# A change to a kernel

A Trainium2 kernel in Tile for eight cores. Each change is traced through the code before it is run; then its result is given, and at the end why.

## The inputs

From the reference program:

~~~python
D_MODEL = 1024
BATCH = 1
SEQ = 512
DEPTH = 2
N_MIXERS = 2
N_A = (DEPTH + 1) // 2
N_B = DEPTH // 2
D_RNN = 1280
LRU_BLOCKS = 16
LRU_BLOCK_W = D_RNN // LRU_BLOCKS
LRU_C = 8.0
LRU_CONV_W = 4
ATTN_GROUPS = ((128, 1), (512, 4), (2048, 16))
N_GROUPS = len(ATTN_GROUPS)
N_HEADS = 16
HEAD_DIM = D_MODEL // N_HEADS
D_ATTN = N_HEADS * HEAD_DIM
D_FF = 2816
FF_CONV_W = 3
LN_EPS = 1e-5
DN_ALPHA = (2 * DEPTH) ** 0.25
DN_BETA = (8 * DEPTH) ** -0.25
NEG = -1e30
kernel_name = "hybrid_rglru_dilated_attn_encoder"
_drawn_inputs = setup_float32
def setup_float32(seed: int = 0) -> dict:
    key = jax.random.key(0)
    ks = jax.random.split(key, 20)
    f32 = jnp.float32
    nrm = lambda k, shape, scale: jax.random.normal(k, shape, f32) * scale
    u = jax.random.uniform(ks[9], (N_A, 2, D_RNN), f32, 0.9, 0.999)
    a0 = u ** (1.0 / LRU_C)
    return {
        "x": jax.random.normal(ks[0], (BATCH, SEQ, D_MODEL), f32),
        "ln_g": 1.0 + nrm(ks[1], (DEPTH, 2, D_MODEL), 0.02),
        "ln_b": nrm(ks[2], (DEPTH, 2, D_MODEL), 0.02),
        "rg_w_in": nrm(ks[3], (N_A, D_MODEL, 2 * D_RNN), D_MODEL ** -0.5),
        "rg_conv_w": nrm(ks[4], (N_A, LRU_CONV_W, D_RNN), LRU_CONV_W ** -0.5),
        "rg_conv_b": nrm(ks[5], (N_A, D_RNN), 0.01),
        "rg_w_a": nrm(ks[6], (N_A, 2, LRU_BLOCKS, LRU_BLOCK_W, LRU_BLOCK_W), LRU_BLOCK_W ** -0.5),
        "rg_b_a": nrm(ks[7], (N_A, 2, D_RNN), 0.01),
        "rg_w_x": nrm(ks[8], (N_A, 2, LRU_BLOCKS, LRU_BLOCK_W, LRU_BLOCK_W), LRU_BLOCK_W ** -0.5),
        "rg_b_x": nrm(ks[10], (N_A, 2, D_RNN), 0.01),
        "rg_lam": jnp.log(a0) - jnp.log1p(-a0),
        "rg_w_out": nrm(ks[11], (N_A, D_RNN, D_MODEL), DN_BETA * D_RNN ** -0.5),
        "at_w_qkv": nrm(ks[12], (N_B, D_MODEL, N_GROUPS * 3 * D_ATTN), D_MODEL ** -0.5),
        "at_w_o": nrm(ks[13], (N_B, D_ATTN, D_MODEL), DN_BETA * D_ATTN ** -0.5),
        "ff_w_up": nrm(ks[14], (DEPTH, D_MODEL, 2 * D_FF), D_MODEL ** -0.5),
        "ff_conv_w": nrm(ks[15], (DEPTH, FF_CONV_W, D_FF), FF_CONV_W ** -0.5),
        "ff_conv_b": nrm(ks[16], (DEPTH, D_FF), 0.01),
        "ff_w_down": nrm(ks[17], (DEPTH, D_FF, D_MODEL), DN_BETA * D_FF ** -0.5),
    }
def setup_float32(seed=0):
    import zlib
    import numpy as np
    out = dict(_drawn_inputs(seed))
    spreads = {}
    factors = {'rg_conv_b': 2.672, 'rg_b_a': 64.0, 'rg_b_x': 64.0, 'ff_conv_b': 8.0}
    for name, (base, spread) in spreads.items():
        noise = np.random.default_rng([zlib.crc32(name.encode()), seed]).standard_normal(out[name].shape)
        drawn = base * np.exp(spread * noise) if base else spread * noise
        out[name] = __import__('jax').numpy.asarray(drawn.astype(out[name].dtype))
    for name, factor in factors.items():
        out[name] = (out[name] * factor).astype(out[name].dtype)
    return out
def setup_inputs():
    return {k: jnp.asarray(v).astype(jnp.bfloat16) for k, v in setup_float32(0).items()}
~~~

## The kernel

This version passes the check below. Parts that the changes do not touch are left out, as marked.

~~~python
import numpy as np
from concourse import mybir
import concourse.bass as bass
AF = mybir.ActivationFunctionType
ALU = mybir.AluOpType
AX = mybir.AxisListType
BF = mybir.dt.bfloat16
F32 = mybir.dt.float32
ALPHA = 4.0 ** 0.25
EPS = 1e-5
BIG = 1e30
NH = 2
M = 64 // NH
NQ = 128 // M
CW = 1024 // NQ
HS = 512 // NH
TW = (128, 128, 96)
def input_shard_spec():
    a = ("core_a", "core_b", "hbm")
    return {
        "rg_conv_w": (None, None, a),
        "rg_conv_b": (None, a),
# ... lines 23 to 30 left out
def _tables():
# ... lines 32 to 34 left out
    d0 = np.abs(p[:, None] - (c[None, :] - 64)).astype(np.float64)
    d0 = np.where(d0 <= 64, d0, BIG)
    d0f = d0.copy()
    d0f[:, :64] = BIG
    d0l = d0.copy()
    d0l[:, 192:] = BIG
    a = np.abs(p[:, None] - p[None, :])
    d1 = np.where(a <= 64, 4.0 * a, BIG)
    d2 = np.where(a % 4 == 0, 4.0 * a, BIG)
    b16 = np.concatenate([d0f, d0, d0l, d1, d2], axis=1)
    sl = np.exp2(-8.0 * np.arange(1, 17, dtype=np.float32) / 16).astype(np.float32)
    import ml_dtypes
    hi = (-8.0 * sl).astype(ml_dtypes.bfloat16).astype(np.float32)
    lo = (-8.0 * sl - hi).astype(np.float32)
    sc = np.zeros((8, 128, 4), np.float32)
    for r in range(8):
        sc[r, :, 0], sc[r, :, 1] = hi[2 * r], lo[2 * r]
        sc[r, :, 2], sc[r, :, 3] = hi[2 * r + 1], lo[2 * r + 1]
    return b16.astype(ml_dtypes.bfloat16), pm.astype(np.float32), sc
def kernel(tc, ins, outs):
    nc = tc.nc
    V, A, P, T, SY = nc.vector, nc.scalar, nc.gpsimd, nc.tensor, nc.sync
    b16_np, pm_np, sc_np = _tables()
    NB16 = b16_np.shape[1]
    b16_d = nc.inline_tensor(b16_np, name="tb16")
# ... lines 60 to 67 left out
    with cst as cp, big as bp, work as wp, psm as pm, psz as pz, pst as pt:
# ... lines 69 to 73 left out
        xr = xp.tile([128, 4, 1024], BF, name="xr")
        xsrc = ins["x"][0].rearrange("(t p) d -> p t d", p=128)
        wrm = cp.tile([128, 256], BF, name="wrm")
        V.memset(wrm[:], 0.0)
        identt = cp.tile([128, 128], BF, name="ident")
        P.memset(identt[:], 0.0)
        P.affine_select(out=identt[:], in_=identt[:], compare_op=ALU.not_equal, fill=1.0, base=0,
                        pattern=[[-1, 128]], channel_multiplier=1)
        ident = identt[:]
        tin = pt.tile([128, 512], F32, name="tin")
        def gate(inst, on):
            tc.add_manual_dep(inst.ins, on.ins.name,
                              mybir.DependencyInfo(mybir.DependencyClass.Sync, mybir.DependencyReason.DATA), reason="pacing")
        def order(inst, on):
            tc.add_manual_dep(inst.ins, on.ins.name,
                              mybir.DependencyInfo(mybir.DependencyClass.NoSync, mybir.DependencyReason.DATA), reason="order")
        def warm(n, src=None):
            for _ in range(n):
                w = wrm if src is None else src
                k = w.shape[0]
                T.matmul(tin[:, 256:512], lhsT=wrm[0:k, 0:128], rhs=w[:, 0:256], start=False, stop=True, skip_group_check=True)
        for t in range(4):
            SY.dma_start(out=xr[:, t, :], in_=xsrc[:, t, :])
        win = rp.tile([128, 8, 2, 160], BF, name="win")
# ... lines 98 to 102 left out
        wA = rp.tile([128, 2, 2, 160], BF, name="wA")
        wB = rp.tile([32, 2, 2, 160], BF, name="wB")
        P.memset(wA[:], 0.0)
        P.memset(wB[:, :, :, 0:80], 0.0)
        for gi, nm in enumerate(("rg_w_a", "rg_w_x")):
# ... lines 108 to 111 left out
        prg = cp.tile([11, 192], BF, name="prg")
        A.dma_start(out=prg[0:4, 0:160], in_=ins["rg_conv_w"][0])
        A.dma_start(out=prg[4:5, 0:160], in_=ins["rg_conv_b"][:, :])
        A.dma_start(out=prg[5:7, 0:160], in_=ins["rg_b_a"][0])
        A.dma_start(out=prg[7:9, 0:160], in_=ins["rg_b_x"][0])
        A.dma_start(out=prg[9:11, 0:160], in_=ins["rg_lam"][0])
        pff = cp.tile([8, 352], BF, name="pff")
        A.dma_start(out=pff[0:6, :], in_=ins["ff_conv_w"].rearrange("l k c -> (l k) c"))
        A.dma_start(out=pff[6:8, :], in_=ins["ff_conv_b"][:, :])
        pmt = cp.tile([128, 128], F32, name="pmt")
        A.dma_start(out=pmt[:], in_=pm_d[:])
        scs = cp.tile([128, 4], F32, name="scs")
        SY.dma_start(out=scs[:], in_=sc_d[bass.ds(pid, 1)].rearrange("r p c -> (r p) c"))
        wout = []
        for b in range(2):
            w = bp.tile([128, 8, 1024], BF, name=f"wout{b}", tag="w16")
# ... lines 128 to 130 left out
        grow = cp.tile([128, 4, CW], BF, name="grow")
        brow = cp.tile([128, 4, CW], BF, name="brow")
# ... lines 133 to 136 left out
        xot = cp.tile([128, NH, CW], BF, name="xot")
# ... lines 138 to 144 left out
        dsr = [ins["ff_w_down"][l].rearrange("(r c) n -> c r n", c=352) for l in range(2)]
        def load(out, src, on):
            dm = SY.dma_start(out=out, in_=src)
            if on is not None:
                gate(dm, on)
        def load_up(l, on=None):
            w = cp.tile([128, 8, 2, 352], BF, name=f"wup{l}", tag="wup")
            for g in (1, 0):
                load(w[:, :, g, :], usr[l][:, :, g, bass.ds(pid * 352, 352)], on)
            wup.append(w)
        def load_dn(l, t, hf, on=None):
            if hf == 0:
                wdn[l].append(bp.tile([128, 8, 1024], BF, name=f"wdn{l}{t}", tag="w16"))
            w = wdn[l][t]
            load(w[0:TW[t], hf * 4:hf * 4 + 4, :], dsr[l][t * 128:t * 128 + TW[t], hf * 4:hf * 4 + 4, :], on)
# ... lines 160 to 164 left out
        tb = cp.tile([128, NB16], BF, name="tb")
        d0f, d0, d0l = tb[:, 0:256], tb[:, 256:512], tb[:, 512:768]
        d1 = tb[:, 768:896].unsqueeze(1).broadcast_to([128, 4, 128])
        d2 = tb[:, 896:1024].unsqueeze(1).broadcast_to([128, 4, 128])
        ones = cp.tile([1, 128], BF, name="ones")
        P.memset(ones[:], 1.0)
        epsr = cp.tile([128, 2], F32, name="epsr")
        P.memset(epsr[:, 0:1], 0.0)
        P.memset(epsr[:, 1:2], EPS)
        def ctile(shape, name, dt=BF):
            return cp.tile(shape, dt, name=name)
        xT = [[ctile([128, 8, HS], f"xT{s}_{h}") for h in range(NH)] for s in range(2)]
        xT.append(xT[0])
        yR = [ctile([128, 8, 2, M], f"yR{h}") for h in range(NH)]
# ... lines 179 to 193 left out
        def tr_ps():
            return pm.tile([128, 1024], BF, name="trp", tag="mm")
        xT0 = rp.tile([128, 8, 512], BF, name="xT0")
# ... lines 197 to 204 left out
        prt = cp.tile([128, 2, 16], F32, name="prt")
        V.tensor_copy(prg[:, 160:192], prg[:, 128:160])
        pp = tr_ps()
# ... lines 208 to 211 left out
        pu3 = cp.tile([128, 3, 3], F32, name="pu3")
# ... lines 213 to 217 left out
        hb = cp.tile([128, 3, 2], F32, name="hb")
        kk = cp.tile([128, 3], F32, name="kk")
        nkk = cp.tile([128, 3], F32, name="nkk")
        V.tensor_scalar(out=nkk[:], in0=pu3[:, :, 2], scalar1=-1.0, scalar2=0.0, op0=ALU.mult, op1=ALU.add)
        A.activation(out=kk[:], in_=nkk[:], func=AF.Softplus)
        V.tensor_scalar(out=nkk[:], in0=kk[:], scalar1=4.0, scalar2=0.0, op0=ALU.mult, op1=ALU.add)
        V.tensor_scalar(out=kk[:], in0=kk[:], scalar1=-4.0, scalar2=0.0, op0=ALU.mult, op1=ALU.add)
        V.tensor_scalar(out=hb[:], in0=pu3[:, :, 0:2], scalar1=0.5, scalar2=0.0, op0=ALU.mult, op1=ALU.add)
        dgA = rp.tile([128, 4, 128], BF, name="dgA")
        dgB = rp.tile([32, 4, 32], BF, name="dgB")
        for k in range(4):
            V.tensor_scalar(out=dgA[:, k, :], in0=ident, scalar1=prt[:, 0, k:k + 1], scalar2=0.0, op0=ALU.mult, op1=ALU.add)
            V.tensor_scalar(out=dgB[:, k, :], in0=ident[0:32, 0:32], scalar1=prt[0:32, 1, k:k + 1], scalar2=0.0,
                            op0=ALU.mult, op1=ALU.add)
        sd = cp.tile([128, 4, 128], BF, name="sd")
        for j in range(4):
            P.tensor_scalar(out=sd[:, j, :], in0=ident, scalar1=scs[:, j:j + 1], scalar2=0.0, op0=ALU.mult, op1=ALU.add)
        mhalf = cp.tile([128, 1], F32, name="mhalf")
        P.memset(mhalf[:], -0.5)
        res = []
        for h in range(NH):
            r0 = cp.tile([128, CW], BF, name=f"res0_{h}")
            P.tensor_scalar(out=r0[:], in0=xo[h], scalar1=ALPHA, scalar2=0.0, op0=ALU.mult, op1=ALU.add)
            res.append(r0)
        def mmtile():
            return pm.tile([128, 512], F32, name="mmt", tag="mm")
        with tc.collective(replica_groups=[list(range(8))], shared_outs=shared, sems=8 * NH) as cc, \
                tc.manual_schedule(engines={mybir.EngineType.PE, mybir.EngineType.SP}):
            sems = list(cc.sems)
            def a2a(dst, src, pat):
                s = sems.pop()
                inc = cc.remote_dma_broadcast_einops(dst[:], src[:], remote_sem=s, rearrange=pat)
                cc.wait_inc(s, inc, acquire=[dst[:]])
            def allg(dst, src, pat):
                s = sems.pop()
                inc = cc.remote_dma_broadcast_einops(dst, src, remote_sem=s, repeat=pat)
                cc.wait_inc(s, inc, acquire=[dst])
            fft = cp.tile([128, 3, 8], F32, name="fft")
            def param_prep():
                pp = tr_ps()
                for t in range(3):
                    T.transpose(pp[0:TW[t], t * 8:t * 8 + 8], pff[:, t * 128:t * 128 + TW[t]], ident[0:8, 0:8])
                V.tensor_copy(fft[:, 0:2, :], pp[:, 0:16].rearrange("p (b c) -> p b c", b=2))
                V.tensor_copy(fft[0:96, 2, :], pp[0:96, 16:24])
            rtp_cm = tc.sbuf_pool(name="rtp", bufs=1, reuse_waits="tile")
            rtp = rtp_cm.__enter__()
            def inproj(ps, g, c0, n):
                for k in range(8):
                    T.matmul(ps, lhsT=win[:, k, g, c0:c0 + n], rhs=xT0[:, k, :], start=(k == 0), stop=(k == 7))
            urs = []
            for c0, n in ((0, 128), (128, 32)):
                pu = mmtile()
                inproj(pu[0:n, :], 1, c0, n)
                ur = rtp.tile([n, 516], BF, name=f"ur{c0}")
# ... lines 272 to 278 left out
            uA = rtp.tile([128, 512], BF, name="uA")
# ... lines 280 to 286 left out
            uB = rtp.tile([64, 512], BF, name="uB")
            V.tensor_scalar(out=uB[:], in0=pc[0:64, :], scalar1=prt[0:64, 1, 4:5], scalar2=0.0, op0=ALU.add, op1=ALU.add)
            us = (uA, uA, uB)
            NP = (128, 128, 64)
            def gates(u, gi):
                ps = mmtile()
                if u < 2:
                    T.matmul(ps[:], lhsT=wA[:, gi, u, 0:128], rhs=uA[:], start=True, stop=False)
                    T.matmul(ps[:], lhsT=wB[:, gi, u, 0:128], rhs=uB[0:32, :], start=False, stop=True)
                else:
                    T.matmul(ps[0:32, :], lhsT=wA[:, gi, 0, 128:160], rhs=uA[:], start=True, stop=False)
                    T.matmul(ps[0:32, :], lhsT=wB[:, gi, 0, 128:160], rhs=uB[0:32, :], start=False, stop=True)
                    T.matmul(ps[32:64, :], lhsT=wA[:, gi, 1, 128:160], rhs=uA[:, ::-1], start=True, stop=False, tile_position=(0, 32))
                    T.matmul(ps[32:64, :], lhsT=wB[:, gi, 1, 128:160], rhs=uB[0:32, ::-1], start=False, stop=True, tile_position=(0, 32))
                return ps
            aas, qs, ius = [], [], []
            for u in range(3):
                n = NP[u]
                pa, px = gates(u, 0), gates(u, 1)
                t1 = rtp.tile([128, 512], F32, name=f"ta{u}", tag="ta", bufs=2)
                A.activation(out=t1[0:n], in_=pa[0:n, :], func=AF.Tanh, scale=0.5, bias=hb[0:n, u, 0:1])
                t2 = rtp.tile([128, 512], BF, name=f"ti{u}", tag="ti", bufs=2)
                A.activation(out=t2[0:n], in_=px[0:n, :], func=AF.Tanh, scale=0.5, bias=hb[0:n, u, 1:2])
                a_ = rtp.tile([n, 512], F32, name=f"aa{u}")
                A.activation(out=a_[:], in_=t1[0:n], func=AF.Exp, scale=kk[0:n, u:u + 1], bias=kk[0:n, u:u + 1])
                th_ = rtp.tile([128, 512], BF, name=f"th{u}", tag="th", bufs=2)
                A.activation(out=th_[0:n], in_=t1[0:n], func=AF.Tanh, scale=nkk[0:n, u:u + 1], bias=nkk[0:n, u:u + 1])
                a2_ = rtp.tile([128, 512], BF, name=f"a2{u}", tag="a2", bufs=2)
                P.tensor_tensor(out=a2_[0:n], in0=a_[:], in1=a_[:], op=ALU.mult)
                q_ = rtp.tile([n, 512], BF, name=f"q{u}")
                V.scalar_tensor_tensor(out=q_[:], in0=a2_[0:n], scalar=1.0, in1=th_[0:n], op0=ALU.add, op1=ALU.mult)
                iu = rtp.tile([n, 512], BF, name=f"iu{u}")
# ... lines 319 to 323 left out
            for b, (c0, n) in enumerate(((0, 128), (128, 32))):
                pg = pz.tile([128, 512], F32, name="z", tag="z")
# ... lines 326 to 330 left out
            for b, n in enumerate((128, 32)):
                g = rtp.tile([n, 512], BF, name=f"gl{b}")
# ... lines 333 to 335 left out
            for u in range(3):
                V.tensor_tensor(out=ius[u][:], in0=ius[u][:], in1=qs[u][:], op=ALU.mult)
                t = rtp.tile([NP[u], 512], BF, name=f"hs{u}")
# ... lines 339 to 343 left out
            hB = rtp.tile([32, 512], BF, name="hB")
# ... lines 345 to 353 left out
            warm(8)
            warm(1, src=hs[2])
            warm(12)
            rtp_cm.__exit__(None, None, None)
            rgp_cm.__exit__(None, None, None)
            def proj(z, lts, rhs_fn, rs, firsts):
                T.matmul(z[:, 0:CW], lhsT=ident, rhs=rs[:], start=True, stop=False, skip_group_check=True)
                n = len(lts)
                for j, lt in enumerate(lts):
                    for q in range(NQ):
                        m = T.matmul(z[q * M:(q + 1) * M, 0:CW], lhsT=lt, rhs=rhs_fn(j, q), start=False, stop=(j == n - 1),
                                     tile_position=(0, q * M), skip_group_check=True)
                        if not firsts:
                            firsts.append(m)
                    yield
            def lnorm(h, z, s):
                bs = wp.tile([128, 6], F32, name="bs")
                st = wp.tile([128, 2], F32, name="st")
# ... lines 372 to 377 left out
                ms = wp.tile([128, 2], F32, name="ms")
                V.tensor_tensor(out=ms[:], in0=pstat[:, 0:2], in1=epsr[:], op=ALU.add)
                var = wp.tile([128, 1], F32, name="var")
                V.scalar_tensor_tensor(out=var[:], in0=ms[:, 0:1], scalar=ms[:, 0:1], in1=ms[:, 1:2], op0=ALU.mult, op1=ALU.subtract)
                V.tensor_scalar(out=var[:], in0=var[:], scalar1=-1.0, scalar2=EPS, op0=ALU.mult, op1=ALU.max)
                rstd = wp.tile([128, 1], F32, name="rstd")
                P.tensor_tensor(out=rstd[:], in0=var[:], in1=mhalf[:], op=ALU.pow)
                zg = wp.tile([128, CW], F32, name="zg")
                V.scalar_tensor_tensor(out=zg[:], in0=z[:, 0:CW], scalar=ms[:, 0:1], in1=grow[:, s, :], op0=ALU.subtract, op1=ALU.mult)
                xn = fS[h] if s == 3 else wp.tile([128, CW], BF, name="xn")
# ... lines 388 to 403 left out
                rn = cp.tile([128, CW], BF, name=f"res{s + 1}_{h}", tag=f"res_{h}", bufs=2)
# ... lines 405 to 407 left out
            def run(g, n=1000):
                for _ in range(n):
                    if next(g, g) is g:
                        return
            def mix(lts, rhs_fn, s, b1, b2, hook=None):
                zs = [pz.tile([128, 512], F32, name=f"z{s}{h}", tag="z") for h in range(NH)]
                f0, f1 = [], []
                run(proj(zs[0], lts[0], rhs_fn, res[0], f0))
                if hook:
                    hook("dnA", f0[0])
                l0 = lnorm(0, zs[0], s)
                next(l0)
                p1 = proj(zs[1], lts[1], rhs_fn, res[1], f1)
                run(p1, b1)
                next(l0)
                run(p1, b2)
                run(l0)
                run(p1)
                if hook:
                    hook("dnB", f1[0])
                l1 = lnorm(1, zs[1], s)
                next(l1)
                warm(3)
                next(l1)
                warm(9)
                run(l1)
                if s < 3:
                    warm(10)
            def hook_rg(at, on):
                if at == "dnA":
                    load_dn(0, 1, 1, on)
                    load_dn(0, 2, 0, on)
            mix([[yR[h][0:(128, 32)[b], r, b, :] for r in range(8) for b in range(2)] for h in range(NH)],
                lambda j, q: wout[j % 2][0:(128, 32)[j % 2], j // 2, q * CW:(q + 1) * CW], 0, 3, 5, hook_rg)
            def ffn(l, s, hook):
                xin = xT[s]
                gsb = [cp.tile([128, 516], BF, name=f"gsb{l}_{t}", tag=f"gsb{t}") for t in range(3)]
                for t in range(3):
                    P.memset(gsb[t][:, 0:2], 0.0)
                    P.memset(gsb[t][:, 514:516], 0.0)
                def up(h):
                    pss = []
                    for t in range(3):
                        w = TW[t]
                        ps = mmtile()
                        for g in (1, 0):
                            for k in range(8):
                                m = T.matmul(ps[0:w, g * 256:(g + 1) * 256], lhsT=wup[l][:, k, g, t * 128:t * 128 + w],
                                             rhs=xin[h][:, k, :], start=(k == 0), stop=(k == 7))
                                if t == 0 and g == 1 and k == 0:
                                    hook("up" + "AB"[h], m)
                        A.copy(gsb[t][0:w, 2 + h * HS:2 + (h + 1) * HS], ps[0:w, 256:512])
                        pss.append(ps)
                    return pss
                def act(h, pss):
                    for t in range(3):
                        w, ps, gs = TW[t], pss[t], gsb[t]
                        c0 = 2 + h * HS
                        acc = wp.tile([128, HS], F32, name="acc")
                        A.activation(out=acc[0:w], in_=ps[0:w, 256:512], func=AF.Identity,
                                     scale=fft[0:w, t, l * 3 + 1:l * 3 + 2], bias=fft[0:w, t, 6 + l:7 + l])
                        V.scalar_tensor_tensor(out=acc[0:w], in0=gs[0:w, c0 - 1:c0 - 1 + HS], scalar=fft[0:w, t, l * 3:l * 3 + 1],
                                               in1=acc[0:w], op0=ALU.mult, op1=ALU.add)
                        V.scalar_tensor_tensor(out=acc[0:w], in0=gs[0:w, c0 + 1:c0 + 1 + HS], scalar=fft[0:w, t, l * 3 + 2:l * 3 + 3],
                                               in1=acc[0:w], op0=ALU.mult, op1=ALU.add)
                        ge = wp.tile([128, HS], BF, name="ge")
                        A.activation(out=ge[0:w], in_=acc[0:w], func=AF.Gelu_apprx_tanh)
                        V.tensor_tensor(out=hS[l][h][0:w, :, t, :], in0=ps[0:w, 0:256].rearrange("p (s i) -> p s i", s=8),
                                        in1=ge[0:w].rearrange("p (s i) -> p s i", s=8), op=ALU.mult)
                    a2a(hR[l][h], hS[l][h], "R p S t n -> S p R t n")
                psA = up(0)
                for t in range(3):
                    w = TW[t]
                    ph = tin[:, 8 + t:9 + t]
                    for k in range(8):
                        T.matmul(ph[0:w, 0:1], lhsT=wup[l][:, k, 1, t * 128:t * 128 + w],
                                 rhs=xin[1][:, k, 0:1], start=(k == 0), stop=(k == 7))
                    V.tensor_copy(gsb[t][0:w, 2 + HS:3 + HS], ph[0:w, 0:1])
                act(0, psA)
                psB = up(1)
                act(1, psB)
                warm(6)
                mix([[hR[l][h][0:TW[t], r, t, :] for r in range(8) for t in range(3)] for h in range(NH)],
                    lambda j, q: wdn[l][j % 3][0:TW[j % 3], j // 3, q * CW:(q + 1) * CW], 2 * l + 1, 0, 12, hook)
            atp_cm = tc.sbuf_pool(name="atp", bufs=1, reuse_waits="tile")
            ap_ = atp_cm.__enter__()
            wqkv = ap_.tile([128, 8, 9, 128], BF, name="wqkv")
            qsrc = ins["at_w_qkv"][0].rearrange("(k p) (j c) -> p k j c", p=128, j=9)
            def load_qkv(js, on):
                for j in js:
                    load(wqkv[:, :, j, :], qsrc[:, :, j, bass.ds(pid * 128, 128)], on)
            wo = bp.tile([128, 8, 1024], BF, name="wo", tag="w16")
            osrc = ins["at_w_o"][0].rearrange("(r p) n -> p r n", p=128)
            def hook0(at, on):
                if at == "upA":
                    load_dn(0, 2, 1, on)
                    load_qkv((0,), on)
                elif at == "upB":
                    load_qkv((1, 3, 4), on)
                elif at == "dnA":
                    load_qkv((6,), on)
                else:
                    load_qkv((7, 2), on)
            def hook1(at, on):
                if at == "upA":
                    load_dn(1, 2, 1, on)
# ... lines 514 to 516 left out
            def qk_mm(g, which, h):
                if h == 0:
                    qk[g, which] = mmtile()
                for k in range(8):
                    m = T.matmul(qk[g, which][:, h * HS:(h + 1) * HS], lhsT=wqkv[:, k, g * 3 + which, :], rhs=x2[h][:, k, :],
                                 start=(k == 0), stop=(k == 7))
                return m
            def qk_ev(g, which):
                ps = qk[g, which]
                t = ap_.tile([128, 512], BF, name=f"qk{g}{which}")
                if g == 0:
                    o_ap, i_ap = t[:], ps[:]
                else:
                    o_ap = t[:].rearrange("p (r a) -> p a r", r=4)
                    i_ap = ps[:].rearrange("p (a r) -> p a r", r=4)
                qk[g, which] = t
                return V.tensor_copy(o_ap, i_ap) if which else A.copy(o_ap, i_ap)
            first4 = [(0, 0), (0, 1), (1, 0), (1, 1)]
            for i, (g, w) in enumerate(first4):
                m = qk_mm(g, w, 0)
                if i == 0:
                    load_qkv((5, 8), m)
                    load(tb[:], b16_d[:], m)
            x2c = ap_.tile([128, 8, 512], BF, name="x2c")
            pl = None
            for i, (g, w) in enumerate(first4):
# ... lines 543 to 550 left out
                ev = qk_ev(g, w)
# ... lines 552 to 561 left out
            va = ap_.tile([128, 12, 4, 64], BF, name="va")
            P.memset(va[:, :, 1:3, :], 1.0)
            def values(j):
                ps = pz.tile([128, 512], F32, name=f"v{j}", tag="z")
                for k in range(8):
                    T.matmul(ps[:, 0:128], lhsT=x2c[:, k, j * 128:(j + 1) * 128], rhs=wqkv[:, k, 2, :], start=(k == 0), stop=(k == 7))
                for k in range(8):
                    T.matmul(ps[:, 128:384], lhsT=x2c[:, k, j::4], rhs=wqkv[:, k, 5::3, :], start=(k == 0), stop=(k == 7))
                A.copy(va[:].rearrange("p (g j) c d -> p g j c d", j=4)[:, :, j, 0::3, :],
                       ps[:, 0:384].rearrange("p (g c d) -> p g c d", g=3, c=2))
            def bias_mms(out_ap, hd, dmat, first):
                T.matmul(out_ap, lhsT=sd[:, 2 * hd, :], rhs=dmat, start=first, stop=False, skip_group_check=True)
                T.matmul(out_ap, lhsT=sd[:, 2 * hd + 1, :], rhs=dmat, start=False, stop=False, skip_group_check=True)
            def band(t):
                return (64 if t == 0 else 0), (192 if t == 3 else 256)
            def scores(hd, lts, rts):
                lo, hi = hd * 64, hd * 64 + 64
                out = []
                for u in range(2):
                    ps = mmtile()
                    for t in (2 * u, 2 * u + 1):
                        c = (t % 2) * 256
                        c0, c1 = band(t)
                        bias_mms(ps[:, c:c + 256], hd, d0f if t == 0 else (d0l if t == 3 else d0), t % 2 == 0)
                        T.matmul(ps[:, c + c0:c + c1], lhsT=lts[0][lo:hi, t * 128:(t + 1) * 128],
                                 rhs=rts[0][lo:hi, t * 128 - 64 + c0:t * 128 - 64 + c1], start=False, stop=False, skip_group_check=True)
                    out.append(ps)
                for g in (1, 2):
                    ps = mmtile()
                    bias_mms(ps[:], hd, d1 if g == 1 else d2, True)
                    for r in range(4):
                        T.matmul(ps[:, r * 128:(r + 1) * 128], lhsT=lts[g][lo:hi, r * 128:(r + 1) * 128],
                                 rhs=rts[g][lo:hi, r * 128:(r + 1) * 128], start=False, stop=False, skip_group_check=True)
                    out.append(ps)
                return out
            def rowmax(hd):
                ps = scores(hd, qT, kT)
                mx = ap_.tile([128, 12], F32, name=f"mx{hd}")
                for u in range(2):
                    V.tensor_reduce(out=mx[:, 2 * u:2 * u + 2], in_=ps[u][:].rearrange("p (t c) -> p t c", t=2), axis=AX.X, op=ALU.max)
                for g in (1, 2):
                    V.tensor_reduce(out=mx[:, 4 * g:4 * g + 4], in_=ps[g + 1][:].rearrange("p (r c) -> p r c", r=4), axis=AX.X, op=ALU.max)
                V.tensor_tensor(out=mx[:, 4:8], in0=mx[:, 4:8], in1=mx[:, 8:12], op=ALU.max)
                mb = ap_.tile([128, 8], BF, name=f"mb{hd}")
                V.tensor_scalar(out=mb[:], in0=mx[:, 0:8], scalar1=-1.0, scalar2=0.0, op0=ALU.mult, op1=ALU.add)
                return mb
            def maxrow(hd, mb):
                pr0, pr1 = mmtile(), mmtile()
                for t in range(4):
                    T.matmul(pr0[0:1, t * 128:(t + 1) * 128], lhsT=mb[:, t:t + 1], rhs=ident, start=True, stop=True)
                    T.matmul(pr1[0:1, t:512:4], lhsT=mb[:, 4 + t:5 + t], rhs=ident, start=True, stop=True)
                r1 = ap_.tile([1, 512], F32, name="r1", bufs=2)
                A.copy(r1[:], pr1[0:1, :])
                nm = ap_.tile([1, 512], BF, name="nm", bufs=2)
                V.tensor_tensor(out=nm[:], in0=pr0[0:1, :], in1=r1[:], op=ALU.min)
                return nm
            def submax(ps, nm):
                for t in range(4):
                    c0, c1 = band(t)
                    T.matmul(ps[t // 2][:, (t % 2) * 256 + c0:(t % 2) * 256 + c1], lhsT=ones[:],
                             rhs=nm[:, t * 128 - 64 + c0:t * 128 - 64 + c1], start=False, stop=True, skip_group_check=True)
                for g in (1, 2):
                    T.matmul(ps[g + 1][:], lhsT=ones[:], rhs=nm[:].rearrange("p (a r) -> p r a", r=4),
                             start=False, stop=True, skip_group_check=True)
                pTs = []
                for i in range(4):
                    pT = ap_.tile([128, 512], BF, name="pT", bufs=4)
                    order(A.activation(out=pT[:], in_=ps[i][:], func=AF.Exp, scale=0.125), pl)
                    pTs.append(pT)
                return pTs
            def attend(hd, pTs):
                ops = pz.tile([128, 512], F32, name=f"o{hd}", tag="z")
                for t in range(4):
                    c0, c1 = band(t)
                    T.matmul(ops[:, t * 128 - 64 + c0:t * 128 - 64 + c1],
                             lhsT=va[:, t, 2 * hd:2 * hd + 2, :].rearrange("p c d -> p (c d)"),
                             rhs=pTs[t // 2][:, (t % 2) * 256 + c0:(t % 2) * 256 + c1], start=(t == 0), stop=False, skip_group_check=True)
                for g in (1, 2):
                    for r in range(4):
                        T.matmul(ops[:, r:512:4], lhsT=va[:, g * 4 + r, 2 * hd:2 * hd + 2, :].rearrange("p c d -> p (c d)"),
                                 rhs=pTs[g + 1][:, r * 128:(r + 1) * 128], start=False, stop=(g == 2), skip_group_check=True)
                vs, ds_ = (slice(0, 64), slice(64, 128)) if hd == 0 else (slice(64, 128), slice(0, 64))
                ld = ap_.tile([128, 512], F32, name="ld")
                order(A.activation(out=ld[vs, :], in_=ops[ds_, :], func=AF.Ln), pl)
                rc = ap_.tile([128, 512], F32, name="rc")
                A.activation(out=rc[vs, :], in_=ld[vs, :], func=AF.Exp, scale=-1.0)
                for h in range(NH):
                    V.tensor_tensor(out=oS[h][vs], in0=ops[vs, h * HS:(h + 1) * HS].rearrange("p (s i) -> p s i", s=8),
                                    in1=rc[vs, h * HS:(h + 1) * HS].rearrange("p (s i) -> p s i", s=8), op=ALU.mult)
            mb0 = rowmax(0)
            values(0)
            values(1)
            mb1 = rowmax(1)
            values(2)
            nm0 = maxrow(0, mb0)
            values(3)
            sT0 = scores(0, kT, qT)
            pT0 = submax(sT0, nm0)
            nm1 = maxrow(1, mb1)
            sT1 = scores(1, kT, qT)
            attend(0, pT0)
            pT1 = submax(sT1, nm1)
            warm(4)
# ... lines 665 to 668 left out
            def hook_at(at, on):
                if at == "dnA":
                    load_dn(1, 1, 1, on)
                    load_dn(1, 2, 0, on)
            mix([[oR[h][:, r, :] for r in range(8)] for h in range(NH)],
                lambda j, q: wo[:, j, q * CW:(q + 1) * CW], 2, 6, 2, hook_at)
# ... lines 675 to 677 left out
~~~

## The check

Each version is built for the chip and then run in the instruction-level simulator with its race detector on. The run must end, and the outputs must be finite and agree with the reference within bounds. A version can fail by a data race, a semaphore race, a deadlock, NaN or inf, wrong values, a read of memory that it has not written, or a refusal by the build. The simulator fills memory that was never written with NaN and refuses most reads of bytes that still belong to an earlier tile. Tile gives a tile its slot at its first write; tiles of one tag take their slots in the order in which the code first writes them, while other ready work may be reordered; a deadlock over slots is found when the kernel is built. The race detector takes semaphore waits and drains, with what follows from them, as order. Queue order serves between TensorE's matmuls and transposes, except in the row-tile case below; on another engine it does not order a compute instruction's write after an earlier compute instruction's read, whatever the distance. It also counts as data races, when nothing orders them, two engines on one PSUM bank and 32-partition quadrant, reads included; two matmuls from different row tiles of one tiling mode into one bank and quadrant; and two Pool instructions in which different Q7 cores both read or both write the same 16 partitions, the cores being counted from each operand's start partition. A wait on an engine's compute instruction covers its earlier compute instructions. Most reads of SBUF or PSUM bytes last written under another tensor's name are refused, padding included.

## Change 1, to the kernel above

~~~diff
--- before.py
+++ after.py
@@ -34,22 +34,19 @@
     c = np.arange(256)
     d0 = np.abs(p[:, None] - (c[None, :] - 64)).astype(np.float64)
     d0 = np.where(d0 <= 64, d0, BIG)
-    d0f = d0.copy()
-    d0f[:, :64] = BIG
-    d0l = d0.copy()
-    d0l[:, 192:] = BIG
     a = np.abs(p[:, None] - p[None, :])
     d1 = np.where(a <= 64, 4.0 * a, BIG)
     d2 = np.where(a % 4 == 0, 4.0 * a, BIG)
-    b16 = np.concatenate([d0f, d0, d0l, d1, d2], axis=1)
+    e1 = (p[:, None] % 32) == np.arange(32)[None, :]
+    e2 = (p[:, None] // 4) == np.arange(32)[None, :]
+    el = (p[:, None] // 32) == np.arange(4)[None, :]
+    er = (p[:, None] % 4) == np.arange(4)[None, :]
+    b16 = np.concatenate([d0, d1, d2, e1, e2, el, er], axis=1)
     sl = np.exp2(-8.0 * np.arange(1, 17, dtype=np.float32) / 16).astype(np.float32)
     import ml_dtypes
-    hi = (-8.0 * sl).astype(ml_dtypes.bfloat16).astype(np.float32)
-    lo = (-8.0 * sl - hi).astype(np.float32)
-    sc = np.zeros((8, 128, 4), np.float32)
+    sc = np.zeros((8, 128, 2), np.float32)
     for r in range(8):
-        sc[r, :, 0], sc[r, :, 1] = hi[2 * r], lo[2 * r]
-        sc[r, :, 2], sc[r, :, 3] = hi[2 * r + 1], lo[2 * r + 1]
+        sc[r, :, 0], sc[r, :, 1] = -8.0 * sl[2 * r], -8.0 * sl[2 * r + 1]
     return b16.astype(ml_dtypes.bfloat16), pm.astype(np.float32), sc
 def kernel(tc, ins, outs):
     nc = tc.nc
@@ -120,7 +117,7 @@
         A.dma_start(out=pff[6:8, :], in_=ins["ff_conv_b"][:, :])
         pmt = cp.tile([128, 128], F32, name="pmt")
         A.dma_start(out=pmt[:], in_=pm_d[:])
-        scs = cp.tile([128, 4], F32, name="scs")
+        scs = cp.tile([128, 2], F32, name="scs")
         SY.dma_start(out=scs[:], in_=sc_d[bass.ds(pid, 1)].rearrange("r p c -> (r p) c"))
         wout = []
         for b in range(2):
@@ -163,11 +160,8 @@
         load_dn(0, 0, 1)
         load_dn(0, 1, 0)
         tb = cp.tile([128, NB16], BF, name="tb")
-        d0f, d0, d0l = tb[:, 0:256], tb[:, 256:512], tb[:, 512:768]
-        d1 = tb[:, 768:896].unsqueeze(1).broadcast_to([128, 4, 128])
-        d2 = tb[:, 896:1024].unsqueeze(1).broadcast_to([128, 4, 128])
-        ones = cp.tile([1, 128], BF, name="ones")
-        P.memset(ones[:], 1.0)
+        e1, e2 = tb[:, 512:544], tb[:, 544:576]
+        el, er = tb[:, 576:580], tb[:, 580:584]
         epsr = cp.tile([128, 2], F32, name="epsr")
         P.memset(epsr[:, 0:1], 0.0)
         P.memset(epsr[:, 1:2], EPS)
@@ -229,9 +223,6 @@
             V.tensor_scalar(out=dgA[:, k, :], in0=ident, scalar1=prt[:, 0, k:k + 1], scalar2=0.0, op0=ALU.mult, op1=ALU.add)
             V.tensor_scalar(out=dgB[:, k, :], in0=ident[0:32, 0:32], scalar1=prt[0:32, 1, k:k + 1], scalar2=0.0,
                             op0=ALU.mult, op1=ALU.add)
-        sd = cp.tile([128, 4, 128], BF, name="sd")
-        for j in range(4):
-            P.tensor_scalar(out=sd[:, j, :], in0=ident, scalar1=scs[:, j:j + 1], scalar2=0.0, op0=ALU.mult, op1=ALU.add)
         mhalf = cp.tile([128, 1], F32, name="mhalf")
         P.memset(mhalf[:], -0.5)
         res = []
@@ -351,9 +342,9 @@
                 a2a(yR[h], yS[h], "R p S b n -> S p R b n")
             param_prep()
             warm(1, src=hs[0])
+            warm(4)
+            warm(1, src=hs[2])
             warm(8)
-            warm(1, src=hs[2])
-            warm(12)
             rtp_cm.__exit__(None, None, None)
             rgp_cm.__exit__(None, None, None)
             def proj(z, lts, rhs_fn, rs, firsts):
@@ -432,13 +423,13 @@
                 warm(9)
                 run(l1)
                 if s < 3:
-                    warm(10)
+                    warm(2)
             def hook_rg(at, on):
                 if at == "dnA":
                     load_dn(0, 1, 1, on)
                     load_dn(0, 2, 0, on)
-            mix([[yR[h][0:(128, 32)[b], r, b, :] for r in range(8) for b in range(2)] for h in range(NH)],
-                lambda j, q: wout[j % 2][0:(128, 32)[j % 2], j // 2, q * CW:(q + 1) * CW], 0, 3, 5, hook_rg)
+            mix([[yR[h][0:(128, 32)[b], r, b, :] for b in range(2) for r in range(8)] for h in range(NH)],
+                lambda j, q: wout[j // 8][0:(128, 32)[j // 8], j % 8, q * CW:(q + 1) * CW], 0, 3, 5, hook_rg)
             def ffn(l, s, hook):
                 xin = xT[s]
                 gsb = [cp.tile([128, 516], BF, name=f"gsb{l}_{t}", tag=f"gsb{t}") for t in range(3)]
@@ -501,13 +492,14 @@
             def hook0(at, on):
                 if at == "upA":
                     load_dn(0, 2, 1, on)
-                    load_qkv((0,), on)
+                    load_qkv((0, 1), on)
                 elif at == "upB":
-                    load_qkv((1, 3, 4), on)
+                    load_qkv((3, 4, 6), on)
                 elif at == "dnA":
-                    load_qkv((6,), on)
+                    load_qkv((7, 2), on)
                 else:
-                    load_qkv((7, 2), on)
+                    load(tb[:], b16_d[:], on)
+                    load_qkv((5,), on)
             def hook1(at, on):
                 if at == "upA":
                     load_dn(1, 2, 1, on)
@@ -535,8 +527,7 @@
             for i, (g, w) in enumerate(first4):
                 m = qk_mm(g, w, 0)
                 if i == 0:
-                    load_qkv((5, 8), m)
-                    load(tb[:], b16_d[:], m)
+                    load_qkv((8,), m)
             x2c = ap_.tile([128, 8, 512], BF, name="x2c")
             pl = None
             for i, (g, w) in enumerate(first4):
@@ -548,6 +539,8 @@
                     load_dn(1, 0, 0, m)
                     load_dn(1, 0, 1, m)
                     load_dn(1, 1, 0, m)
+                    load_dn(1, 1, 1, m)
+                    load_dn(1, 2, 0, m)
                 ev = qk_ev(g, w)
                 if pl is None:
                     pl = A.preload_act_table_set("natural_log_exp_and_others")
@@ -561,85 +554,108 @@
                 V.tensor_copy(x2c[:, :, h * HS:(h + 1) * HS], x2[h][:])
             va = ap_.tile([128, 12, 4, 64], BF, name="va")
             P.memset(va[:, :, 1:3, :], 1.0)
-            def values(j):
-                ps = pz.tile([128, 512], F32, name=f"v{j}", tag="z")
-                for k in range(8):
-                    T.matmul(ps[:, 0:128], lhsT=x2c[:, k, j * 128:(j + 1) * 128], rhs=wqkv[:, k, 2, :], start=(k == 0), stop=(k == 7))
-                for k in range(8):
-                    T.matmul(ps[:, 128:384], lhsT=x2c[:, k, j::4], rhs=wqkv[:, k, 5::3, :], start=(k == 0), stop=(k == 7))
-                A.copy(va[:].rearrange("p (g j) c d -> p g j c d", j=4)[:, :, j, 0::3, :],
-                       ps[:, 0:384].rearrange("p (g c d) -> p g c d", g=3, c=2))
-            def bias_mms(out_ap, hd, dmat, first):
-                T.matmul(out_ap, lhsT=sd[:, 2 * hd, :], rhs=dmat, start=first, stop=False, skip_group_check=True)
-                T.matmul(out_ap, lhsT=sd[:, 2 * hd + 1, :], rhs=dmat, start=False, stop=False, skip_group_check=True)
+            bias = cp.tile([128, 2, 512], F32, name="bias")
+            for hd in range(2):
+                P.tensor_scalar(out=bias[:, hd, :], in0=tb[:, 0:512], scalar1=scs[:, hd:hd + 1], scalar2=0.0, op0=ALU.mult, op1=ALU.add)
+            s32 = bp.tile([128, 2, 8, 256], F32, name="s32", tag="w16")
+            pr = ap_.tile([128, 2, 8, 256], BF, name="pr")
+            mx = ap_.tile([128, 2, 8], F32, name="mx")
+            nmx = ap_.tile([128, 2, 8], F32, name="nmx")
             def band(t):
                 return (64 if t == 0 else 0), (192 if t == 3 else 256)
-            def scores(hd, lts, rts):
+            def values_band():
+                ps = pz.tile([128, 512], F32, name="vb", tag="z")
+                for m in range(3):
+                    for k in range(8):
+                        T.matmul(ps[:, m * 128:(m + 1) * 128], lhsT=x2c[:, k, m * 128 + 64:m * 128 + 192], rhs=wqkv[:, k, 2, :],
+                                 start=(k == 0), stop=(k == 7))
+                for p0, c0 in ((0, 448), (64, 0)):
+                    for k in range(8):
+                        T.matmul(ps[p0:p0 + 64, 384:512], lhsT=x2c[:, k, c0:c0 + 64], rhs=wqkv[:, k, 2, :], start=(k == 0), stop=(k == 7),
+                                 tile_position=(0, p0))
+                A.copy(va[:, 0:4, 0::3, :], ps[:].rearrange("p (m c d) -> p m c d", m=4, c=2))
+            def values_dil(r):
+                ps = pz.tile([128, 512], F32, name=f"v{r}", tag="z")
+                for k in range(8):
+                    T.matmul(ps[:, 0:256], lhsT=x2c[:, k, r::4], rhs=wqkv[:, k, 5::3, :], start=(k == 0), stop=(k == 7))
+                A.copy(va[:].rearrange("p (g r) c d -> p g r c d", g=3)[:, 1:3, r, 0::3, :],
+                       ps[:, 0:256].rearrange("p (g c d) -> p g c d", g=2, c=2))
+            def scores(hd):
                 lo, hi = hd * 64, hd * 64 + 64
+                for i in range(4):
+                    ps = mmtile()
+                    for t in (2 * i, 2 * i + 1):
+                        c = (t % 2) * 256
+                        if t < 4:
+                            c0, c1 = band(t)
+                            T.matmul(ps[:, c + c0:c + c1], lhsT=qT[0][lo:hi, t * 128:(t + 1) * 128],
+                                     rhs=kT[0][lo:hi, t * 128 - 64 + c0:t * 128 - 64 + c1], start=True, stop=True, skip_group_check=True)
+                            bi = bias[:, hd, c0:c1]
+                        else:
+                            c0, c1, r = 0, 256, t - 4
+                            for g in (1, 2):
+                                T.matmul(ps[:, c + (g - 1) * 128:c + g * 128], lhsT=qT[g][lo:hi, r * 128:(r + 1) * 128],
+                                         rhs=kT[g][lo:hi, r * 128:(r + 1) * 128], start=True, stop=True, skip_group_check=True)
+                            bi = bias[:, hd, 256:512]
+                        V.tensor_tensor_reduce(out=s32[:, hd, t, c0:c1], in0=ps[:, c + c0:c + c1], in1=bi, scale=0.125, scalar=-3e38,
+                                               op0=ALU.add, op1=ALU.max, accum_out=mx[:, hd, t:t + 1])
+            def joint_max(hd):
+                mb = ap_.tile([128, 8], BF, name="mb", bufs=2)
+                V.tensor_scalar(out=mb[:], in0=mx[:, hd, :], scalar1=-1.0, scalar2=0.0, op0=ALU.mult, op1=ALU.add)
+                ra = ap_.tile([128, 32, 4], BF, name="ra", bufs=2)
+                V.tensor_tensor(out=ra[:], in0=e1.unsqueeze(2).broadcast_to([128, 32, 4]),
+                                in1=mb[:, 4:8].unsqueeze(1).broadcast_to([128, 32, 4]), op=ALU.mult)
+                rb = ap_.tile([128, 4, 32], BF, name="rb", bufs=2)
+                V.tensor_tensor(out=rb[:], in0=e2.unsqueeze(1).broadcast_to([128, 4, 32]),
+                                in1=mb[:, 0:4].unsqueeze(2).broadcast_to([128, 4, 32]), op=ALU.mult)
+                pd = tin[:, 16 + 8 * hd:24 + 8 * hd]
+                T.matmul(pd[:, 0:4], lhsT=ra[:].rearrange("p a r -> p (a r)"), rhs=el, start=True, stop=True, skip_group_check=True)
+                T.matmul(pd[:, 4:8], lhsT=rb[:].rearrange("p t a -> p (t a)"), rhs=er, start=True, stop=True, skip_group_check=True)
+                V.tensor_tensor(out=nmx[:, hd, :], in0=pd, in1=mb[:], op=ALU.min)
+                for t in range(8):
+                    c0, c1 = band(t) if t < 4 else (0, 256)
+                    order(A.activation(out=pr[:, hd, t, c0:c1], in_=s32[:, hd, t, c0:c1], func=AF.Exp, bias=nmx[:, hd, t:t + 1]), pl)
+            def prob_t(hd):
                 out = []
                 for u in range(2):
-                    ps = mmtile()
-                    for t in (2 * u, 2 * u + 1):
-                        c = (t % 2) * 256
-                        c0, c1 = band(t)
-                        bias_mms(ps[:, c:c + 256], hd, d0f if t == 0 else (d0l if t == 3 else d0), t % 2 == 0)
-                        T.matmul(ps[:, c + c0:c + c1], lhsT=lts[0][lo:hi, t * 128:(t + 1) * 128],
-                                 rhs=rts[0][lo:hi, t * 128 - 64 + c0:t * 128 - 64 + c1], start=False, stop=False, skip_group_check=True)
-                    out.append(ps)
-                for g in (1, 2):
-                    ps = mmtile()
-                    bias_mms(ps[:], hd, d1 if g == 1 else d2, True)
-                    for r in range(4):
-                        T.matmul(ps[:, r * 128:(r + 1) * 128], lhsT=lts[g][lo:hi, r * 128:(r + 1) * 128],
-                                 rhs=rts[g][lo:hi, r * 128:(r + 1) * 128], start=False, stop=False, skip_group_check=True)
-                    out.append(ps)
+                    pp = tr_ps()
+                    for i in range(8):
+                        t, sd = 4 * u + i // 2, i % 2
+                        if t == 0 and sd == 0:
+                            T.transpose(pp[64:128, 0:128], pr[:, hd, 0, 64:128], ident, tile_position=(0, 64))
+                        elif t == 3 and sd == 1:
+                            T.transpose(pp[0:64, i * 128:(i + 1) * 128], pr[:, hd, 3, 128:192], ident)
+                        else:
+                            T.transpose(pp[:, i * 128:(i + 1) * 128], pr[:, hd, t, sd * 128:(sd + 1) * 128], ident)
+                    pT = ap_.tile([128, 1024], BF, name=f"pT{hd}{u}", tag=f"pT{u}")
+                    if u == 0:
+                        V.tensor_copy(pT[:, 128:896], pp[:, 128:896])
+                        A.copy(pT[64:128, 0:128], pp[64:128, 0:128])
+                        A.copy(pT[0:64, 896:1024], pp[0:64, 896:1024])
+                    else:
+                        V.tensor_copy(pT[:], pp[:])
+                    out.append(pT)
                 return out
-            def rowmax(hd):
-                ps = scores(hd, qT, kT)
-                mx = ap_.tile([128, 12], F32, name=f"mx{hd}")
-                for u in range(2):
-                    V.tensor_reduce(out=mx[:, 2 * u:2 * u + 2], in_=ps[u][:].rearrange("p (t c) -> p t c", t=2), axis=AX.X, op=ALU.max)
-                for g in (1, 2):
-                    V.tensor_reduce(out=mx[:, 4 * g:4 * g + 4], in_=ps[g + 1][:].rearrange("p (r c) -> p r c", r=4), axis=AX.X, op=ALU.max)
-                V.tensor_tensor(out=mx[:, 4:8], in0=mx[:, 4:8], in1=mx[:, 8:12], op=ALU.max)
-                mb = ap_.tile([128, 8], BF, name=f"mb{hd}")
-                V.tensor_scalar(out=mb[:], in0=mx[:, 0:8], scalar1=-1.0, scalar2=0.0, op0=ALU.mult, op1=ALU.add)
-                return mb
-            def maxrow(hd, mb):
-                pr0, pr1 = mmtile(), mmtile()
-                for t in range(4):
-                    T.matmul(pr0[0:1, t * 128:(t + 1) * 128], lhsT=mb[:, t:t + 1], rhs=ident, start=True, stop=True)
-                    T.matmul(pr1[0:1, t:512:4], lhsT=mb[:, 4 + t:5 + t], rhs=ident, start=True, stop=True)
-                r1 = ap_.tile([1, 512], F32, name="r1", bufs=2)
-                A.copy(r1[:], pr1[0:1, :])
-                nm = ap_.tile([1, 512], BF, name="nm", bufs=2)
-                V.tensor_tensor(out=nm[:], in0=pr0[0:1, :], in1=r1[:], op=ALU.min)
-                return nm
-            def submax(ps, nm):
-                for t in range(4):
-                    c0, c1 = band(t)
-                    T.matmul(ps[t // 2][:, (t % 2) * 256 + c0:(t % 2) * 256 + c1], lhsT=ones[:],
-                             rhs=nm[:, t * 128 - 64 + c0:t * 128 - 64 + c1], start=False, stop=True, skip_group_check=True)
-                for g in (1, 2):
-                    T.matmul(ps[g + 1][:], lhsT=ones[:], rhs=nm[:].rearrange("p (a r) -> p r a", r=4),
-                             start=False, stop=True, skip_group_check=True)
-                pTs = []
-                for i in range(4):
-                    pT = ap_.tile([128, 512], BF, name="pT", bufs=4)
-                    order(A.activation(out=pT[:], in_=ps[i][:], func=AF.Exp, scale=0.125), pl)
-                    pTs.append(pT)
-                return pTs
             def attend(hd, pTs):
                 ops = pz.tile([128, 512], F32, name=f"o{hd}", tag="z")
+                def vh(i, rows=slice(0, 128)):
+                    return va[rows, i, 2 * hd:2 * hd + 2, :].rearrange("p c d -> p (c d)")
+                first = True
                 for t in range(4):
-                    c0, c1 = band(t)
-                    T.matmul(ops[:, t * 128 - 64 + c0:t * 128 - 64 + c1],
-                             lhsT=va[:, t, 2 * hd:2 * hd + 2, :].rearrange("p c d -> p (c d)"),
-                             rhs=pTs[t // 2][:, (t % 2) * 256 + c0:(t % 2) * 256 + c1], start=(t == 0), stop=False, skip_group_check=True)
-                for g in (1, 2):
-                    for r in range(4):
-                        T.matmul(ops[:, r:512:4], lhsT=va[:, g * 4 + r, 2 * hd:2 * hd + 2, :].rearrange("p c d -> p (c d)"),
-                                 rhs=pTs[g + 1][:, r * 128:(r + 1) * 128], start=False, stop=(g == 2), skip_group_check=True)
+                    for sd in range(2):
+                        rows = slice(0, 128)
+                        i = t - 1 + sd
+                        if t == 0 and sd == 0:
+                            rows, i = slice(64, 128), 3
+                        elif t == 3 and sd == 1:
+                            rows, i = slice(0, 64), 3
+                        T.matmul(ops[:, t * 128:(t + 1) * 128], lhsT=vh(i, rows), rhs=pTs[0][rows, (2 * t + sd) * 128:(2 * t + sd + 1) * 128],
+                                 start=first, stop=False, skip_group_check=True)
+                        first = False
+                for r in range(4):
+                    for g in range(2):
+                        T.matmul(ops[:, r:512:4], lhsT=vh(4 + 4 * g + r), rhs=pTs[1][:, (2 * r + g) * 128:(2 * r + g + 1) * 128],
+                                 start=False, stop=(g == 1), skip_group_check=True)
                 vs, ds_ = (slice(0, 64), slice(64, 128)) if hd == 0 else (slice(64, 128), slice(0, 64))
                 ld = ap_.tile([128, 512], F32, name="ld")
                 order(A.activation(out=ld[vs, :], in_=ops[ds_, :], func=AF.Ln), pl)
@@ -648,29 +664,23 @@
                 for h in range(NH):
                     V.tensor_tensor(out=oS[h][vs], in0=ops[vs, h * HS:(h + 1) * HS].rearrange("p (s i) -> p s i", s=8),
                                     in1=rc[vs, h * HS:(h + 1) * HS].rearrange("p (s i) -> p s i", s=8), op=ALU.mult)
-            mb0 = rowmax(0)
-            values(0)
-            values(1)
-            mb1 = rowmax(1)
-            values(2)
-            nm0 = maxrow(0, mb0)
-            values(3)
-            sT0 = scores(0, kT, qT)
-            pT0 = submax(sT0, nm0)
-            nm1 = maxrow(1, mb1)
-            sT1 = scores(1, kT, qT)
+            scores(0)
+            values_band()
+            scores(1)
+            joint_max(0)
+            values_dil(0)
+            values_dil(1)
+            joint_max(1)
+            values_dil(2)
+            values_dil(3)
+            pT0 = prob_t(0)
             attend(0, pT0)
-            pT1 = submax(sT1, nm1)
-            warm(4)
+            pT1 = prob_t(1)
             attend(1, pT1)
             for h in range(NH):
                 a2a(oR[h], oS[h], "R p S n -> S p R n")
             warm(14)
-            def hook_at(at, on):
-                if at == "dnA":
-                    load_dn(1, 1, 1, on)
-                    load_dn(1, 2, 0, on)
             mix([[oR[h][:, r, :] for r in range(8)] for h in range(NH)],
-                lambda j, q: wo[:, j, q * CW:(q + 1) * CW], 2, 6, 2, hook_at)
+                lambda j, q: wo[:, j, q * CW:(q + 1) * CW], 2, 6, 2)
             atp_cm.__exit__(None, None, None)
             ffn(1, 2, hook1)
~~~

### Trace

1. The diff in order.
- `_tables`: `b16` becomes d0 (256), d1, d2 (128 each), e1, e2 (32 each), el, er (4 each), 584 columns; `sc` becomes [8,128,2].
- `scs` is [128,2]; `ones`, `sd` and the slices of `tb` go, and e1, e2, el, er replace them.
- Warm counts change on `tin`.
- Mix 0 runs `b` outside `r`.
- `hook0` moves qkv slices and loads `tb`; `load_dn(1,1,1)` and `load_dn(1,2,0)` move from `hook_at` into the first4 loop; `hook_at` goes.
- Attention is rewritten: `bias` in `cp`, `s32` in tag `w16`, `pr`, `mx`, `nmx`, `ra`, `rb` in `ap_`, PSUM tags `mm` and `z`, and columns 16 to 31 of `tin`.

2. Table slices. 0:256 is d0, 256:384 d1, 384:512 d2, then e1 at 512:544, e2 at 544:576, el at 576:580, er at 580:584. These match the new slices. `bias[:, hd, :]` is `tb[:, 0:512]` times `scs[:, hd:hd+1]`, and `scs` is loaded as before. The largest magnitude is about 6e30, finite in F32.

3. Loads. Is every qkv slice loaded once? upA has 0, 1; upB 3, 4, 6; dnA 7, 2; dnB 5; first4 8. All nine are present. `tb` is written at dnB of mix 1, and its first reader is the Pool `bias` op, later in code, which Tile makes wait. `wdn[1]` receives (0,0), (0,1), (1,0), (1,1), (2,0), then (2,1) at `hook1` upA, so all six halves arrive. `mix` tests `if hook`, so None is legal.

4. Mix 0. Trip j=0 is b=0, r=0; j=7 is b=0, r=7; j=8 is b=1, r=0; j=15 is b=1, r=7. The rhs uses `wout[j // 8]` and `j % 8`, the same pairs. `(128, 32)[j // 8]` matches the lhsT rows. Sound.

5. Slots of `w16`. `s32` takes 2*8*256*4 = 16384 bytes, the same as 8*1024*2. First writes run wout0, wout1, wdn00, wdn01, wdn02, then wo and wdn10, wdn11, wdn12, then s32. Can s32 find a slot? Once mixes 0 and 1 finish, both wouts and the three wdn0 tiles are free. The tiles alive through attention are wo (read in mix 2), three wdn1 (read in the last mix) and s32, five in all. With five slots this fits; with four, s32 would wait on a tile read only after itself. The pool's `bufs` is in a line left out. The old `hook_rg` starts wdn02 at mix 0's first matmul, while both wouts, wdn00 and wdn01 live, which suits five slots but does not prove it. The question stays open.

6. Scores. For hd=0, t=0, band is 64..256; the matmul writes those columns and the reduce reads exactly those. For t=3, 0..192. For t=4, g=1 writes 256-wide half columns 0:128, g=2 128:256. Each `start=True` clears bits and not data, as the Trainium skill's PSUM page says, and nothing accumulates afterwards. The DVE op takes one PSUM input and one SBUF input, legal. With scale applied after the add, (qk + bias)/8 is qk/8 minus slope times distance, matching the old Exp scale of 0.125. The order inside that builder is not printed; the -8 factor in `sc` fits only that one. A later `mm` tile of head 1 reuses a bank only after Vector's reads.

7. Joint maximum. Band slot (p,t) is query 128t+p; dilated slot (p,r) is query 4p+r. For pd[:,0:4], row m=4a+r, column t: e1 and el pick k=32t+a, giving mb[32t+a, 4+r], query 128t+4a+r = 128t+m. Correct. For pd[:,4:8], row m=32t+a, column r: e2 and er pick k=4a+r, giving mb[4a+r, t], query 128t+4a+r = 4m+r. Correct. Both layouts therefore use the same minimum of bf16 values. `tin` is shared with `warm` columns 256:512; Tile serializes the Vector read against PE writes of that bank.

8. Values. va index m=0..2 holds positions 128m+64 to 128m+191; index 3 holds 448..511 in partitions 0:64 and 0..63 in partitions 64:128. In `attend`, tile t, side sd has keys starting at 128(t-1+sd)+64, index t-1+sd. For t=0, sd=0, rows 64:128 of index 3 are keys 0..63. For t=3, sd=1, rows 0:64 are 448..511. Dilated index 4+4g+r equals what `[:, 1:3, r]` writes. The column-tile writes in `values_band` start at partitions 0 and 64, different quadrants, so their `start=True` clears do not meet.

9. Transposes. u=0, i=0 writes partitions 64:128 only, i=7 partitions 0:64 only, i=1..6 all. Vector copies columns 128:896; Scalar copies exactly the two halves. No unwritten byte is read in `pp`, `pr` or `pT`. Vector and Scalar read one PSUM bank: is that a collision? Tile's same-bank tracking serializes two engines within a tensor, so no. Runs of 128 bf16 are even and aligned, so pairs land at their own addresses.

10. Row tiles in `attend`. The first matmul has rows 64:128 (K=64), then six with K=128, then rows 0:64 (K=64), all into one bank of `ops`. Are two row tiles of one mode unordered? Between them stand full-array matmuls that occupy both row tiles, so each half is adjacent only to a full matmul, another mode. Queue order through the full one should link them. The Trainium skill does not say this outright for tiling-mode switches, so it stays a real risk. Accumulation is right: only the first clears, columns 0:128 to 384:512 overwrite on first touch, dilated terms add.

11. Slots and space. `pT0` and `pT1` have one buffer per tag; head 1's copies wait for `attend(0)`, earlier on PE, so no cycle. The `z` tiles of `values_band` and `values_dil` are freed by Scalar copies that depend on nothing later. `cp` gains about 2 KiB and `ap_` about 3 KiB; the total cannot be formed.

12. Weighing. No definite fault appears. Open are the `w16` slot count (deadlock at build if four), and the row tiles of step 10 (a race if the full matmuls do not order them). The riskiest new access is `s32` in `w16`; what supports it is five live tiles with wdn02 loaded beside four others. A pass is the forecast.

Verdict before the run: it passes the check (chance of passing: 66 in 100).

### Result

The version failed with a data race.

~~~text
concourse.bass_interp.WorkerRaceCondition: Worker process crashed during simulation: 1 (exit code 1), 2 (exit code 1), 3 (exit code 1), 4 (exit code 1), 5 (exit code 1), 6 (exit code 1), 7 (exit code 1), 8 (exit code 1)
Worker 1 raised bass_rust.PsumBankConflict: PSUM bank conflict (core 0): PE WRITE(o0_1505) and the earlier PE WRITE(o0_1505) both use PSUM bank 6, partitions 0-31, and nothing orders them: the earlier instruction is PE instruction #1652 and engine PE is only synchronized with PE instructions through #1634. PSUM collision: two Tensor Engine matmuls from different row tiles (stationary operands at SBUF partitions 64 and 0, tiling mode 64x128) write the same PSUM bank quadrant (partitions 0-127 and 0-127) without ordering. The PE array runs different row tiles of one tiling mode concurrently; on  [cut]
Prior Instruction I-1506 :  PE Matmult wait:S[Activation_88]>=65 out=[dt.float32@o0_1505_set:[[512, 128], [1, 128]]] in=[dt.bfloat16@pT00_1490_set+65536:[[1024, 64], [1, 128]], dt.bfloat16@va_1308_set+197376:[[3072, 64], [1, 128]]] start_tensor_calc=True stop_tensor_calc=False tile_size=(64, 128) tile_position=(64, 0) ldweights=False  layer=timed_kernel
Current Instruction I-1513 :  PE Matmult wait:S[Activation_88]>=66 out=[dt.float32@o0_1505_set+384:[[512, 128], [1, 128]]] in=[dt.bfloat16@pT00_1490_set+896:[[1024, 64], [1, 128]], dt.bfloat16@va_1308_set+768:[[3072, 64], [1, 128]]] start_tensor_calc=False stop_tensor_calc=False tile_size=(64, 128) tile_position=(0, 0) ldweights=False  layer=timed_kernel
Prior Instruction Traceback:
File "kernel.py", line 677, in kernel
attend(0, pT0)
File "kernel.py", line 652, in attend
T.matmul(ops[:, t * 128:(t + 1) * 128], lhsT=vh(i, rows), rhs=pTs[0][rows, (2 * t + sd) * 128:(2 * t + sd + 1) * 128],
~~~

## Trying a fix

Step 10 names this pair: I-1506, tile_position (64, 0), and I-1513, tile_position (0, 0), write `o0_1505` in bank 6; PE is synchronized only through #1634. The full matmuls between them supply no order. Zeroing the missing `pT` halves lets both matmuls use all 128 rows, without a stall.

~~~diff
--- before.py
+++ after.py
@@ -630,4 +630,6 @@
                     pT = ap_.tile([128, 1024], BF, name=f"pT{hd}{u}", tag=f"pT{u}")
                     if u == 0:
+                        V.memset(pT[0:64, 0:128], 0.0)
+                        V.memset(pT[64:128, 896:1024], 0.0)
                         V.tensor_copy(pT[:, 128:896], pp[:, 128:896])
                         A.copy(pT[64:128, 0:128], pp[64:128, 0:128])
@@ -639,16 +641,11 @@
             def attend(hd, pTs):
                 ops = pz.tile([128, 512], F32, name=f"o{hd}", tag="z")
-                def vh(i, rows=slice(0, 128)):
-                    return va[rows, i, 2 * hd:2 * hd + 2, :].rearrange("p c d -> p (c d)")
+                def vh(i):
+                    return va[:, i, 2 * hd:2 * hd + 2, :].rearrange("p c d -> p (c d)")
                 first = True
                 for t in range(4):
                     for sd in range(2):
-                        rows = slice(0, 128)
-                        i = t - 1 + sd
-                        if t == 0 and sd == 0:
-                            rows, i = slice(64, 128), 3
-                        elif t == 3 and sd == 1:
-                            rows, i = slice(0, 64), 3
-                        T.matmul(ops[:, t * 128:(t + 1) * 128], lhsT=vh(i, rows), rhs=pTs[0][rows, (2 * t + sd) * 128:(2 * t + sd + 1) * 128],
+                        i = (t - 1 + sd) % 4
+                        T.matmul(ops[:, t * 128:(t + 1) * 128], lhsT=vh(i), rhs=pTs[0][:, (2 * t + sd) * 128:(2 * t + sd + 1) * 128],
                                  start=first, stop=False, skip_group_check=True)
                         first = False
~~~

Every matmul into `ops` now spans all 128 rows, so no row tiles meet and queue order serves. The zeroed halves meet finite, fully written rows of `va` index 3 and add nothing to values or denominators. No space is added; head 1's memsets wait for `attend(0)` as its copies do. The remaining risk is a later fault that the stop in head 0 hid, such as wrong values or the moved loads. Chance of passing: 83 in 100.

The patched version passed the check.

The run passed, though not on a chip, and confirms the 128-row contraction with the two memsets together; neither hunk was tested alone. It cures the conflict, for both heads, since both use `attend`. What it gives up is the half-row contraction: each head adds two Vector memsets. "without a stall" is unsupported: the edge matmuls now also wait for those memsets, and stalls were not measured. The printed code shows no other place to mend.

## Why change 1 failed

The check excepts row tiles from TensorE queue order, and disjoint columns of `ops` do not help, since the conflict goes by bank and quadrant. Before the change `attend` read all 128 rows of `va` and `pTs`, so no row tiles arose there. The Trainium skill's PSUM page reports error 1004 or wrong sums for such a collision; whether the six full matmuls would keep this pair apart on silicon was not run.

The trace in hindsight. Step 10 found the pair but kept it as a mere risk: "Queue order through the full one should link them." That order was assumed, although the check excepts row tiles from TensorE queue order with no exemption for matmuls in between. Its phrase that each half is "adjacent only to a full matmul, another mode" answers the wrong question, since the two halves share one mode and adjacency is not the test. Step 12's "No definite fault appears" was therefore false, and it ranked the `w16` slot count as the riskiest access; this build reached simulation, so no slot deadlock was found, and the patched version leaves that tag alone. Step 8 was right about the V layout, and the patched version keeps it. Step 9 was sound about `pT` for the half-row reads; full-row reads are what make the memsets necessary.

To carry over. When an edge case narrows a matmul's contraction rows, compare the start partitions of every narrowed matmul into one PSUM bank and 32-partition quadrant: two different row tiles of one tiling mode need an order other than the queue, even with full-array matmuls between them.
